# A change to a kernel

A Trainium2 kernel in raw Bass. Each change is traced through the code before it is run; then its result is given, and at the end why.

## The inputs

From the reference program:

~~~python
D_MODEL = 1024
BATCH = 1
SEQ = 256
DEPTH = 1
BLOCK = 128
EPS = 1e-6
MLA_HEADS = 8
MLA_NOPE = 64
MLA_ROPE = 32
MLA_V = 64
MLA_KV_RANK = 256
ROPE_THETA = 10000.0
DIL_PATTERNS = ((128, 1), (512, 4), (2048, 16))
N_DIL_GROUPS = 3
DIL_HEADS = 8
DIL_HEAD_DIM = 64
N_EXPERT_GROUPS = 4
EXPERTS_PER_GROUP = 8
N_EXPERTS = N_EXPERT_GROUPS * EXPERTS_PER_GROUP
TOP_K_EXPERT = 2
D_FF_EXPERT = 256
MLA_Q_COLS = MLA_HEADS * (MLA_NOPE + MLA_ROPE)
DIL_COLS = 3 * N_DIL_GROUPS * DIL_HEADS * DIL_HEAD_DIM
GATE_COLS = 2 * D_MODEL
IN_COLS = MLA_Q_COLS + MLA_KV_RANK + MLA_ROPE + DIL_COLS + GATE_COLS
DEPTH_2 = 2
HEAD_DIM = 128
MOBA_HEADS = 4
RET_HEADS = 4
MOBA_BLOCK = 256
MOBA_TOPK = 3
MOBA_QCHUNK = 32
RET_CHUNK = 128
CONV_WIDTH = 3
PEER_HEADS = 8
PEER_NKEYS = 128
PEER_NEXPERTS = PEER_NKEYS * PEER_NKEYS
PEER_TOPK = 16
PEER_DKEY = 256
PEER_TOKCHUNK = 128
N_EVEN = (DEPTH_2 + 1) // 2
N_ODD = DEPTH_2 // 2
MOBA_W = MOBA_HEADS * HEAD_DIM
RET_W = RET_HEADS * HEAD_DIM
def setup_inputs(seed=0):
    out = dict(first_inputs(seed))
    for name, value in second_inputs(seed + 1).items():
        if name != "x":
            out[name + "_2"] = value
    return out
def setup_inputs(seed=0):
    import zlib
    import numpy as np
    out = dict(_drawn_inputs(seed))
    spreads = {}
    factors = {'b_gate': 8.0,
     'q_norm_mla': 5.386,
     'k_norm_mla': 4.509,
     'q_norm_dil': 8.0,
     'b_router_group': 24.736,
     'b_router_expert': 3.621,
     'norm_ffn_2': 5.43,
     'final_norm_2': 8.004}
    for name, (base, spread) in spreads.items():
        noise = np.random.default_rng([zlib.crc32(name.encode()), seed]).standard_normal(out[name].shape)
        drawn = base * np.exp(spread * noise) if base else spread * noise
        out[name] = jnp.asarray(drawn.astype(out[name].dtype))
    for name, factor in factors.items():
        out[name] = (out[name] * factor).astype(out[name].dtype)
    return out
~~~

## The kernel

This version passes the check below. Parts that the changes do not touch are left out, as marked.

~~~python
from contextlib import ExitStack
import numpy as np
import concourse.bass as bass
from concourse import mybir
P = 128
F32 = mybir.dt.float32
I32 = mybir.dt.int32
U32 = mybir.dt.uint32
ALU = mybir.AluOpType
ACT = mybir.ActivationFunctionType
X = mybir.AxisListType.X
EPS = 1e-6
NEG = -1e30
T = 256
D = 1024
NSLOT = 6
# ... lines 17 to 21 left out
NX = 11
NTILE = 16
# ... lines 24 to 27 left out
class Signal:
    def __init__(self, sem):
        self.sem, self.n, self.now, self.plan = sem, 0, {}, None
# ... lines 31 to 37 left out
    def at(self, name):
        return self.now.get(name, 1) if self.plan is None else self.plan[name]
    def restart(self):
        self.plan, self.now, self.n = self.now, {}, 0
class Table:
# ... lines 43 to 46 left out
    def __getitem__(self, name):
        return self.now.get(name, self.missing) if self.plan is None else self.plan[name]
    def all_of(self, name):
        return (self.now if self.plan is None else self.plan).get(name, ())
# ... lines 51 to 63 left out
def build(nc, a, out):
    ctx = ExitStack()
    with ctx:
# ... lines 67 to 75 left out
        pe, ve, ac, po = signal("s_pe_done"), signal("s_dve_done"), signal("s_act_done"), signal("s_pool_done")
        landed = [signal(f"s_slot_landed{i}") for i in range(NSLOT + NX)]
# ... lines 78 to 86 left out
        hT = sb("hT", [P, 8, T])
        ring = sb("ring", [P, NSLOT, 2048])
        ident = sb("ident", [P, P])
        gain = sb("gain", [P, 2, D])
        small = sb("small", [P, 2560])
        arena = sb("arena", [P, AR])
        vecs = sb("vecs", [P, 848])
        pos_i = sb("pos_i", [P, 2], I32)
        cm = sb("causal", [P, 384])[:, :]
        banks = ctx.enter_context(nc.psum_tensor("banks", [P, 8, 512], F32))
        smallp = [0]
        def sm(*shape):
            n = int(np.prod(shape))
            v = small[:, smallp[0]:smallp[0] + n]
            smallp[0] += n
            assert smallp[0] <= 2560
            if len(shape) == 2:
                v = v.rearrange("p (a b) -> p a b", a=shape[0])
            if len(shape) == 3:
                v = v.rearrange("p (a b c) -> p a b c", a=shape[0], b=shape[1])
            return v
        def row(ap, n):
            return ap.unsqueeze(0).to_broadcast([P, n])
        def kview(w):
            return w.rearrange("(k p) n -> p k n", p=P)
        class Rings:
            def __init__(self):
# ... lines 114 to 120 stand in the diff
                b = self.bank % 8
                self.bank += 1
                if hold:
                    self.held.add(b)
                before, self.owner[b] = self.owner[b], name
                bank_of[name] = b
# ... lines 127 to 142 stand in the diff
        norms = ("attn", "ffn", "mix0", "ffn20", "mix1", "ffn21", "fin")
        gain_of = {n: i % 2 for i, n in enumerate(norms)}
        gain_src = {"attn": a["norm_attn"][0], "ffn": a["norm_ffn"][0], "mix0": a["norm_mix_2"][0],
                    "ffn20": a["norm_ffn_2"][0], "mix1": a["norm_mix_2"][1], "ffn21": a["norm_ffn_2"][1],
                    "fin": a["final_norm_2"]}
        ssn = {n: sm(2) for n in norms}
        Pj = arena[:, 0:2 * 7712].rearrange("p (c n) -> p c n", c=2)
        off = 2 * 7712
        qd = arena[:, off:off + 3072].rearrange("p (j t) -> p j t", t=T)
        kd = arena[:, off + 3072:off + 6144].rearrange("p (j t) -> p j t", t=T)
        off += 6144
        Bm = arena[:, off:off + 3 * 128 + 3 * 256]
        off += 1152
        E_of = {"mla": [arena[:, off + 256 * i:off + 256 * (i + 1)] for i in range(4)],
                "dil": [arena[:, 0:768]] + [arena[:, off + 768 * i:off + 768 * (i + 1)] for i in range(3)]}
        off += 2304
        pt_at = off
        off += 1536
        kv_all = arena[:, off:off + 2048]
        kv = kv_all.rearrange("p (c n) -> p c n", c=2)
        kv4 = kv_all.rearrange("p (c h n) -> p c h n", c=2, h=8)
        assert off + 2048 <= AR
        moba_at = arena[:, AR - 1280:AR]
        kv_at = off
        PT_of = {"mla": [arena[:, pt_at + 256 * i:pt_at + 256 * (i + 1)] for i in range(4)],
# ... lines 168 to 178 left out
        nckv = vecs[:, 0:256]
        scratch = gain[:, 0, :]
        rb = sm(36)
        rw = sm(8, 36)
        iota32, ids, iota128, ones, tri, tri32 = sm(36), sm(4), sm(P), sm(P), sm(P), sm(32)
        i32 = iota32[:, 0:32]
        posf, ang, kk_, sn, cs = sm(2), sm(2, 16), sm(2, 16), sm(2, 16), sm(2, 16)
        ssq = sm(2, 24)
        ssc = sm(2)
        mx = sm(4, 2)
        den = sm(16)
        rden = sm(8)
        rden64_of = {"mla": xn[:, 1, 0:512], "dil": scratch[:, 0:512]}
        ssd = sm(96)
        cw = sm(24)
        iota16 = sm(16)
        tops, hid = sm(2, 128), sm(2, 128)
        top3 = tops.rearrange("p c (h k) -> p c h k", h=8)
        hid3 = hid.rearrange("p c (h k) -> p c h k", h=8)
        gz = sm(4)
        def past(e, mark, *of):
            for s in of:
                if s.at(mark):
                    e.wait_ge(s.sem, s.at(mark))
# ... lines 203 to 210 stand in the diff
        def tile(e, name, n):
            s = slot_of[name]
            e.wait_ge(landed[s].sem, landed[s].at(name))
            return ring[:, s, :] if n == 0 else ring[:, s, :].rearrange("p (k c) -> p k c", k=n)
        def used(name):
            spent[name] = (pe.sem, pe.n)
        def parts(n, kn):
            per = min(max(1, 2048 // n), 4 if n == 512 else 8)
            return [(k, min(per, kn - k)) for k in range(0, kn, per)]
        def load_tiles(e, name, w, at_, c0, n, kn=8):
            for i, (k, m) in enumerate(parts(n, kn)):
                load(e, (name, c0, k), w[at_ + i])
        def product_part(e, name, c0, n, lhs, k, m, kn):
            if k == 0:
                for c in range(2):
                    rings.take((name, c0, c), hold=True)
            s = slot_of[(name, c0, k)]
            wt = ring[:, s, 0:m * n].rearrange("p (k c) -> p k c", k=m)
            e.wait_ge(landed[s].sem, landed[s].at((name, c0, k)))
            for c in range(2):
                b = bank_of[(name, c0, c)]
                before = bank_before[(name, c0, c)]
                if k == 0 and before is not None:
                    e.wait_ge(*emptied[before])
                for i in range(m):
                    r = e.matmul(banks[:, b, 0:n], lhs[:, k + i, c * P:(c + 1) * P], wt[:, i, :],
# ... lines 237 to 240 left out
            used((name, c0, k))
# ... lines 242 to 247 left out
        rings.take = take
# ... lines 249 to 251 left out
        def chunk_product(e, kind, c0, c, k):
            name, s = (kind, c0, c), slot_of[(kind, c0, k)]
            if k == 0:
                _, before = rings.take(name, hold=True)
                if before is not None:
                    e.wait_ge(*emptied[before])
            wt = ring[:, s, :].rearrange("p (k c) -> p k c", k=4)
            e.wait_ge(landed[s].sem, landed[s].at((kind, c0, k)))
            for i in range(4):
                r = e.matmul(banks[:, bank_of[name], :], hT[:, k + i, c * P:(c + 1) * P], wt[:, i, :],
                             start=(k + i == 0), stop=(k + i == 7))
            r.then_inc(pe.sem, pe.up(name))
            if c == 1:
                used((kind, c0, k))
            if k == 4:
                rings.drop(name)
        def turn(e, name, blocks):
            b, before = rings.take(name)
            if before is not None:
                e.wait_ge(*emptied[before])
            m = blocks[0].shape[1]
            for i, s in enumerate(blocks):
                r = e.transpose(banks[0:m, b, i * P:(i + 1) * P], s, ident[:, :])
            r.then_inc(pe.sem, pe.up(name))
        def act_unload(e, name, dst, src):
            e.wait_ge(pe.sem, pe.at(name))
            e.copy(dst, src).then_inc(ac.sem, ac.up(name))
            emptied[name] = (ac.sem, ac.n)
        def dve_unload(e, name, dst, src):
            e.wait_ge(pe.sem, pe.at(name))
            e.tensor_copy(dst, src).then_inc(ve.sem, ve.up(name))
# ... lines 283 to 308 left out
        def pe_turn_chunk(e, n, c, src):
            for k in (0, 4):
                turn(e, ("hT", n, c, k), [src[:, (k + i) * P:(k + i + 1) * P] for i in range(4)])
# ... lines 312 to 316 left out
            e.wait_ge(ac.sem, ac.at(("hT", n, c, 0)))
            e.wait_ge(ve.sem, ve.at(("hT", n, c, 4)))
        def sp_residual(e, n, w):
            for c0 in (0, 512):
                for k in (0, 4):
                    load(e, ("res" + n, c0, k), w[c0 // 256 + k // 4])
        def pe_residual(e, n, lhs, second, mid0, mid1, ready):
            def half(c, c0):
                name = ("res" + n, c0, "c", c)
                b, before = rings.take(name, hold=True)
                if before is not None:
                    e.wait_ge(*emptied[before])
                for k in (0, 4):
                    s = slot_of[("res" + n, c0, k)]
                    wt = ring[:, s, :].rearrange("p (k c) -> p k c", k=4)
                    e.wait_ge(landed[s].sem, landed[s].at(("res" + n, c0, k)))
                    for i in range(4):
                        r = e.matmul(banks[:, b, :], lhs[:, k + i, c * P:(c + 1) * P], wt[:, i, :],
                                     start=(k + i == 0), stop=(k + i == 7))
                    r.then_inc(pe.sem, pe.up(name))
                    if c == 1:
                        used(("res" + n, c0, k))
# ... lines 339 to 390 left out
        def groups(job):
            out_, at, col = [], 512, 0
            for p in job["parts"]:
# ... lines 394 to 396 left out
                out_[-1].append((at, p, col))
                at += p[2]
                col += p[2]
# ... lines 400 to 404 left out
        def pe_attend(e, tag, jobs, fills, fill):
# ... lines 406 to 408 left out
            for n in range(len(jobs) + 2):
                if n < len(jobs):
                    for gi, ps in enumerate(groups(jobs[n])):
                        b, before = rings.take((tag, "s", n, gi))
                        if before is not None:
# ... lines 414 to 424 left out
                if n >= 2:
# ... lines 426 to 428 left out
                    if job["oc"] == 0 and bank_before[name] is not None:
# ... lines 430 to 436 left out
        def dve_attend(e, tag, jobs, fills, fill, norm):
            E, _ = attend_at[tag]
            for n in range(len(jobs) + 2):
                if n < len(jobs):
# ... lines 441 to 444 left out
                    for gi, ps in enumerate(groups(job)):
                        b = bank_of[(tag, "s", n, gi)]
                        e.wait_ge(pe.sem, pe.at((tag, "s", n, gi)))
                        for at, p, col in ps:
                            e.scalar_tensor_tensor(E[:, i, col:col + p[2]], p[3], p[4], banks[:, b, at:at + p[2]],
# ... lines 450 to 493 left out
        def pe_pairs(e, tag, jobs, among):
            E, PT = E_of[tag], PT_of[tag]
            n_ = len(jobs) // 2
            def scores(i):
                plan = score_plan(jobs[2 * i], jobs[2 * i + 1])
                last = {b: at_ for at_, (b, _, _, _) in enumerate(plan)}
                seen = set()
                for at_, (b, h, g, col) in enumerate(plan):
                    name, part = (tag, "s", i, b), jobs[2 * i + h]["parts"][g]
                    if b not in seen:
                        seen.add(b)
                        _, before = rings.take(name)
                        if before is not None:
                            e.wait_ge(*emptied[before])
                    r = e.matmul(banks[:, bank_of[name], col:col + part[2]], part[0], part[1], start=True, stop=True)
                    if last[b] == at_:
# ... lines 510 to 519 left out
            def values(i):
                c, k, m = jobs[2 * i]["c"], i % 4, blocks_of(jobs[2 * i])
                name = (tag, "o", c)
                if k == 0:
                    _, before = rings.take(name, hold=True)
                    if before is not None:
# ... lines 526 to 545 left out
        def dve_pairs(e, tag, jobs, among):
            E = E_of[tag]
            n_ = len(jobs) // 2
            def softmax(n):
# ... lines 550 to 553 left out
                for b, h, g, col in score_plan(jobs[n - n % 2], jobs[n - n % 2 + 1]):
                    if h == n % 2:
                        name, part = (tag, "s", n // 2, b), job["parts"][g]
                        e.wait_ge(pe.sem, pe.at(name))
                        e.scalar_tensor_tensor(E[i][:, at_:at_ + part[2]], part[3], part[4],
                                               banks[:, bank_of[name], col:col + part[2]],
                                               ALU.mult, ALU.add).then_inc(ve.sem, ve.up())
                        emptied[name] = (ve.sem, ve.n)
                        at_ += part[2]
# ... lines 563 to 627 left out
        IN_AT = {c0: 2 * i for i, c0 in enumerate(IN_COLS)}
# ... lines 629 to 640 left out
        def sp_fill_step(e, c0, half):
            if c0 >= 5664 and half == 0:
                lo = c0 - 5664
                load(e, ("bias", c0), row(b_gate[lo:lo + 512], 512))
            load(e, ("in", c0, 4 * half), w_in[IN_AT[c0] + half])
# ... lines 646 to 702 left out
        def tensor_first(e):
# ... lines 704 to 757 left out
            for c in range(2):
                e.wait_ge(ve.sem, ve.at(("dil", "OT", c)))
                for c0 in (0, 512):
                    name, s = ("o_dil", c0, c), slot_of[("o_dil", c0, 0)]
                    _, before = rings.take(name)
                    if before is not None:
                        e.wait_ge(*emptied[before])
                    e.wait_ge(landed[s].sem, landed[s].at(("o_dil", c0, 0)))
                    wt = ring[:, s, :].rearrange("p (k c) -> p k c", k=4)
                    for k in range(4):
                        r = e.matmul(banks[:, bank_of[name], :], OT_of["dil"][:, k, c * P:(c + 1) * P], wt[:, k, :],
                                     start=(k == 0), stop=(k == 3))
                    r.then_inc(pe.sem, pe.up(name))
                    if c:
                        used(("o_dil", c0, 0))
# ... lines 773 to 916 left out
        def scalar_first(e):
# ... lines 918 to 923 left out
            for name, at, src in (("qn_dil", 448, "q_norm_dil"), ("kn_dil", 640, "k_norm_dil")):
                g = fetched(name)
                e.dma_start(vecs[:, at:at + 192],
                            row(a[src].rearrange("l g d -> (l g d)"), 192)).then_inc(g.sem, g.up("all", by=16))
# ... lines 928 to 934 left out
            e.wait_ge(pe.sem, pe.at(("hT", "attn", 1, 4)))
# ... lines 936 to 999 left out
        def gpsimd_first(e):
# ... lines 1001 to 1005 left out
            def bring(name, dst, src):
                g = fetched(name)
                e.dma_start(dst, src).then_inc(g.sem, g.up("all", by=16))
# ... lines 1009 to 1022 left out
            e.iota(iota32, [[1, 36]], base=0, channel_multiplier=0,
                   allow_small_or_imprecise_dtypes=True).then_inc(po.sem, po.up())
            e.iota(iota128, [[1, P]], base=0, channel_multiplier=0,
                   allow_small_or_imprecise_dtypes=True).then_inc(po.sem, po.up())
            e.iota(iota16, [[1, 16]], base=0, channel_multiplier=0,
                   allow_small_or_imprecise_dtypes=True).then_inc(po.sem, po.up())
            e.iota(ids.rearrange("p (c k) -> p c k", c=2), [[2 * P, 2], [1, 2]], base=0, channel_multiplier=2,
# ... lines 1030 to 1038 left out
        at = [0]
# ... lines 1040 to 1061 left out
        both = place(5 * D)
        xg = both[:, 0:3 * D].rearrange("p (i d) -> p i d", i=3)
        gT = both[:, 3 * D:5 * D].rearrange("p (i k t) -> p i k t", i=2, k=8)
        yb = both[:, 0:4 * D].rearrange("p (c k d) -> p c k d", c=2, k=2)
# ... lines 1066 to 1068 left out
        more = place((NX - 2) * 2048).rearrange("p (i n) -> p i n", i=NX - 2)
        homes = [ring[:, i, :] for i in range(NSLOT)] + [more[:, i, :] for i in range(NX - 2)]
# ... lines 1071 to 1081 left out
        def sp_expert(e, n, h, part, second):
            name = ("x", n, h, part)
            s, before = rings.next_slot(name)
            if before is not None:
                e.wait_ge(*spent[before])
            elif s == NSLOT + NX - 2:
                e.wait_ge(fetched("h_rows").sem, fetched("h_rows").at("all"))
                e.wait_ge(pe.sem, pe.at(("lg", 1)))
            if n < NTILE:
                src = w_x[n + NTILE * h, part]
            elif isinstance(e, Counting):
                src = w_x[0, part]
            else:
                src = w_x[bass.ds(second[h], 1), part].rearrange("a p n -> (a p) n")
            e.dma_start(slot_tile(s), src).then_inc(landed[s].sem, landed[s].up(name, by=16))
        def sp_tiles(e, lo, hi):
            second = {}
            def fetch(n, parts_):
# ... lines 1100 to 1103 left out
                for part in parts_:
                    for h in range(2):
                        sp_expert(e, n, h, part, second.get(n))
# ... lines 1107 to 1111 left out
        def pe_tiles(e, lo, hi, came):
# ... lines 1113 to 1118 left out
            def weights(n, part, m):
                out_ = []
                for h in range(2):
                    s = slot_of[("x", n, h, part)]
                    e.wait_ge(landed[s].sem, landed[s].at(("x", n, h, part)))
                    out_.append(slot_tile(s).rearrange("p (k c) -> p k c", k=m))
                return out_
            def up(n):
# ... lines 1127 to 1129 left out
                if before is not None:
                    e.wait_ge(*emptied[before])
                for part in range(2):
                    wt = weights(n, part, 4)
                    for k in range(4):
                        for h in range(2):
                            r = e.matmul(banks[H * h:H * h + H, b, :], gT[:, n % 2, 4 * part + k, H * h:H * h + H],
                                         wt[h][:, k, :], start=(part == 0 and k == 0), stop=(part == 1 and k == 3))
                    r.then_inc(pe.sem, pe.up(("up", n)))
                    for h in range(2):
                        used(("x", n, h, part))
# ... lines 1141 to 1143 left out
            def down(n):
                e.wait_ge(ac.sem, ac.at(("heT", n)))
                wt = weights(n, 2, 2)
                for hf in range(2):
                    b, before = rings.take(("down", n, hf))
                    if before is not None:
                        e.wait_ge(*emptied[before])
                    for f in range(2):
                        for h in range(2):
                            r = e.matmul(banks[H * h:H * h + H, b, :], heT[:, n % 2, f, H * h:H * h + H],
                                         wt[h][:, f, hf * 512:(hf + 1) * 512], start=(f == 0), stop=(f == 1))
                    r.then_inc(pe.sem, pe.up(("down", n, hf)))
                for h in range(2):
                    used(("x", n, h, 2))
# ... lines 1158 to 1254 left out
        def sync_moe(e):
            sp_residual(e, "ffn", a["c_w_out"])
            past(e, "first", pe, ve, ac)
            rings.widen(NSLOT + NX)
            sp_tiles(e, 0, NTILE)
            over_branch(e, count_over(e), landed, lambda: sp_tiles(e, NTILE, NT))
            rings.narrow(NSLOT)
        def tensor_moe(e):
            def ready(e, c):
                await_hT(e, "m", c)
            def second(e):
                e.wait_ge(ve.sem, ve.at(("m", 512, 1)))
                pe_turn_chunk(e, "m", 1, Pj[:, 1, 5664:6688])
                pe.mark("first")
            def router(e, c):
                b, before = rings.take(("lg", c), hold=True)
                if before is not None:
# ... lines 1272 to 1283 left out
            def bank(name):
                b, before = rings.take(name)
                if before is not None:
# ... lines 1287 to 1313 left out
        def vector_moe(e):
            past(e, "first", pe, ac)
# ... lines 1316 to 1454 left out
        def scalar_moe(e):
# ... lines 1456 to 1459 left out
            act_residual(e, "ffn", lambda e: store_rows(e, 0), nothing, lambda e: past(e, "first", pe))
# ... lines 1461 to 1487 left out
        def gpsimd_moe(e):
            past(e, "first", pe, ve, ac)
# ... lines 1490 to 1529 left out
        def sync_even(e):
            for j in (0, 1):
                for k in (0, 4):
# ... lines 1533 to 1535 left out
                    load(e, ("even", 512 * j, k), w_e[2 * j + k // 4])
            for c0, half in [(1024, 0), (1024, 1)] + FILL2:
                load(e, ("even", c0, 4 * half), w_e[c0 // 256 + half])
            for c0, k in JOIN:
                load(e, ("join", c0, k), w_e_out[c0 // 256 + k // 4])
        def pe_ret_scores(e, c):
# ... lines 1542 to 1546 left out
            for g, heads in enumerate(RET[c]):
                b, before = rings.take(("rs", c, g))
                if before is not None:
                    e.wait_ge(*emptied[before])
                for i, h in enumerate(heads):
# ... lines 1552 to 1556 left out
        def pe_ret_values(e, c):
            b, before = rings.take(("ro", c))
            if before is not None:
# ... lines 1560 to 1562 left out
            for g, heads in enumerate(RET[c]):
# ... lines 1564 to 1572 left out
        def pe_join(e, c, c0, k):
            name = ("joined", c, c0)
            if k == 0:
                _, before = rings.take(name, hold=True)
                if before is not None:
                    e.wait_ge(*emptied[before])
            s = slot_of[("join", c0, k)]
            wt = ring[:, s, :].rearrange("p (k c) -> p k c", k=4)
            e.wait_ge(landed[s].sem, landed[s].at(("join", c0, k)))
            e.wait_ge(ac.sem, ac.at(("cat", c, k)))
            for i in range(4):
                r = e.matmul(banks[:, bank_of[name], :], catT[c][:, k + i, :], wt[:, i, :],
                             start=(k + i == 0), stop=(k + i == 7))
            r.then_inc(pe.sem, pe.up(name))
            if c == 1:
                used(("join", c0, k))
# ... lines 1589 to 1595 left out
            e.wait_ge(ac.sem, ac.at(("hT", "mix0", 0, 4)))
# ... lines 1597 to 1672 left out
        def vector_even(e):
# ... lines 1674 to 1737 left out
            moment[0] = "first"
# ... lines 1739 to 1746 left out
        def scalar_even(e):
            act_turned_chunk(e, "mix0", 1)
            past(e, "moe", pe, ve, po)
            for name, dst, src in (("tab", tab, "c_rope2"), ("dec", dec, "c_decay")):
                g = fetched(name)
                e.dma_start(dst, a[src]).then_inc(g.sem, g.up("all", by=16))
# ... lines 1753 to 1793 left out
            act_texp(e, 0, 0, 0)
        def gpsimd_even(e):
            pool_rsqrt(e, ssq[:, 0, 0:4], ("rms", 0))
            pool_norm(e, "ffn20", 0)
            pool_rsqrt(e, ssq[:, 1, 0:4], ("rms", 1))
        at[0] = 0
        rows = place(NB * 2 * D).rearrange("p (i d) -> p i d", i=NB)
        qp = [place(512) for _ in range(2)]
        sc0 = [place(256) for _ in range(2)]
        sc1 = [place(256) for _ in range(8)]
        cand = place(256)
        eq = place(256)
        diag = place(NDIAG * P).rearrange("p (i n) -> p i n", i=NDIAG)
        vals = place(32).rearrange("p (j n) -> p j n", j=2)
        ti = place(32).rearrange("p (j n) -> p j n", j=2)
        iu = place(32).bitcast(U32).rearrange("p (j n) -> p j n", j=2)
        pu, pu_hi, pu_lo = [place(16).bitcast(U32) for _ in range(3)]
        eix = place(256).bitcast(U32).rearrange("p (c n) -> p c n", c=2)
        af, e1, e2 = place(16), place(16), place(16)
        gsum, grec = place(1), place(1)
        kt = place(2048).rearrange("p (j n) -> p j n", j=16)
        ub = place(D)
        yT = ub.rearrange("p (k t) -> p k t", k=8)
        bgb = place(512)
# ... lines 1818 to 1831 stand in the diff
        def put(p, *what):
            beside.setdefault(p, []).append(what)
        def norm_steps(p, n, c):
            put(p, "square", n, c)
            put(p + 1, "mean", n, c)
            put(p + 2, "normed", n, c)
        def head_steps(p, c, h):
            for i in range(8):
                put(p + i, "q", c, h, i)
            put(p + 9, "sc", c, h)
        put(2, "joined", 1)
        norm_steps(3, "ffn20", 1)
        put(6, "turn", "ffn20", 1)
        for h in range(2):
            put(8 + h, "second", h)
        for h in range(2, 8):
            put(10 if h == 2 else 16 * (h - 2) + 4, "scores", h)
        choices_at[13] = (0, 0, 2, 4)
        for j in range(3, 16):
            choices_at[16 * (j - 2) + 8] = (0, j // 8, j % 8, 3)
        put(12, "gain", "ffn21", "ffn20")
        put(SEG + 2, "keys")
        for c in range(2):
            base = SEG * (c + 1)
            norm_steps(base + 4, "mix1", c)
            put(base + 5, "edge", c)
            put(base + 7, "turn", "mix1", c)
# ... lines 1859 to 1865 stand in the diff
                put(base + at_b, "turn_b", c, hf)
            for hf in range(2):
                for k in range(8):
# ... lines 1869 to 1877 stand in the diff
            for h in range(8):
                load(e, ("wq", 0, h), w_q[0, h])
            for p in range(LAST):
# ... lines 1881 to 1894 stand in the diff
            wt = ring[:, s, :].rearrange("p (k c) -> p k c", k=8)
            e.wait_ge(landed[s].sem, landed[s].at(("wq", L, h)))
            b, before = rings.take(("q", L, h, cs_))
            if before is not None:
                e.wait_ge(*emptied[before])
            for f in range(2):
                for k in range(8):
                    r = e.matmul(banks[:, b, f * T + lo:f * T + hi], wt[:, k, f * P:(f + 1) * P], hT[:, k, lo:hi],
                                 start=(k == 0), stop=(k == 7))
            r.then_inc(pe.sem, pe.up(("q", L, h, cs_)))
            if cs_[-1] == 1:
                used(("wq", 0, h))
            b, before = rings.take(("sc", L, h, cs_))
            if before is not None:
                e.wait_ge(*emptied[before])
            g = fetched(f"kt{L}")
            e.wait_ge(g.sem, g.at("all"))
            e.wait_ge(ac.sem, ac.at(("q", L, h, cs_)))
            for c in cs_:
                for f in range(2):
                    r = e.matmul(banks[:, b, (2 * c + f) * P:(2 * c + f + 1) * P],
                                 qp[h % 2][:, f * T + c * P:f * T + (c + 1) * P], kt[:, 2 * h + f, :],
                                 start=True, stop=True)
            r.then_inc(pe.sem, pe.up(("sc", L, h, cs_)))
        def act_score(e, L, h, cs_):
            lo, hi = P * cs_[0], P * (cs_[-1] + 1)
            if h >= 2:
                e.wait_ge(pe.sem, pe.at(("sc", L, h - 2, (1,) if h < 4 else (0, 1))))
            act_unload(e, ("q", L, h, cs_), qp[h % 2].rearrange("p (f t) -> p f t", f=2)[:, :, lo:hi],
                       banks[:, bank_of[("q", L, h, cs_)], :].rearrange("p (f t) -> p f t", f=2)[:, :, lo:hi])
            e.wait_ge(pe.sem, pe.at(("sc", L, h, cs_)))
            b = bank_of[("sc", L, h, cs_)]
            if 0 in cs_:
                if h >= 2:
                    e.wait_ge(ve.sem, ve.at(("scfree", L, 0, h - 2)))
                e.copy(sc0[h % 2], banks[:, b, 0:256]).then_inc(ac.sem, ac.up(("sc", L, 0, h)))
            if 1 in cs_:
# ... lines 1932 to 1940 stand in the diff
                await_hT(e, "ffn20", 1)
                pe_score(e, 0, what[1], (1,))
            if kind == "scores":
                pe_score(e, 0, what[1], (0, 1))
            if kind == "turn":
                _, n, c = what
                e.wait_ge(ve.sem, ve.at(("xn", n, c)))
# ... lines 1948 to 1954 stand in the diff
                        e.wait_ge(*emptied[before])
                    await_hT(e, "mix1", c)
                wt = tile(e, w, 4)
                r = e.matmul(banks[:, bank_of[name], :], hT[:, k, c * P:(c + 1) * P], wt[:, k % 4, :],
                             start=(k == 0), stop=(k == 7))
                if k % 4 == 3:
                    r.then_inc(pe.sem, pe.up(name))
                    used(w)
                if k == 7:
# ... lines 1964 to 1974 stand in the diff
                name, w = ("oddres", c, hf), ("oddout", c, hf, k - k % 4)
                if k == 0:
# ... lines 1977 to 1983 stand in the diff
                    r.then_inc(pe.sem, pe.up(name))
                    used(w)
                if k == 7:
                    rings.drop(name)
            if kind == "q":
                _, c, h, i = what
                name = ("q", 1, c, h)
                if i == 0:
                    _, before = rings.take(name, hold=True)
                    if before is not None:
# ... lines 1994 to 2007 stand in the diff
                b, before = rings.take(("sc", 1, c, h))
                if before is not None:
                    e.wait_ge(*emptied[before])
                e.wait_ge(fetched("kt1").sem, fetched("kt1").at("all"))
                e.wait_ge(ac.sem, ac.at(("q", 1, c, h)))
                for f in range(2):
                    r = e.matmul(banks[:, b, f * P:(f + 1) * P], qp[h % 2][:, f * P:(f + 1) * P], kt[:, 2 * h + f, :],
                                 start=True, stop=True)
                r.then_inc(pe.sem, pe.up(("sc", 1, c, h)))
        def act_beside(e, what):
            kind = what[0]
            if kind == "second":
                act_score(e, 0, what[1], (1,))
            if kind == "scores":
                act_score(e, 0, what[1], (0, 1))
            if kind == "gain":
                e.wait_ge(ve.sem, ve.at(("xn", what[2], 1)))
                gain_fetch(e, what[1])
            if kind == "keys":
                e.wait_ge(pe.sem, pe.at(("sc", 0, 7, (0, 1))))
                g = fetched("kt1")
                e.dma_start(kt, a["c_keys"][1]).then_inc(g.sem, g.up("all", by=16))
            if kind == "square":
                _, n, c = what
                e.wait_ge(ve.sem, ve.at({"ffn20": ("joined", c, 512), "mix1": ("x", "peer", 0, c), "ffn21": ("oddres", c, 1),
                                         "fin": ("x", "peer", 1, c)}[n]))
                act_square(e, n, c)
            if kind == "turn":
# ... lines 2036 to 2042 stand in the diff
            if kind == "turn_u":
                _, c, hf = what
                e.wait_ge(ve.sem, ve.at(("edge", c)))
                act_unload(e, ("uT", c, hf), uT[:, 4 * hf:4 * hf + 4, 2:130], turned(("uT", c, hf), P, 4))
            if kind == "q" and what[3] == 7:
                _, c, h, _ = what
                e.wait_ge(pe.sem, pe.at(head_before(c, h)))
                act_unload(e, ("q", 1, c, h), qp[h % 2][:, 0:2 * P], banks[:, bank_of[("q", 1, c, h)], 0:2 * P])
            if kind == "sc":
                _, c, h = what
                if c:
                    e.wait_ge(ve.sem, ve.at(("scfree", 0, 1, h)))
                else:
                    e.wait_ge(ve.sem, ve.at(("scfree", 1, 0, h - 2) if h >= 2 else ("scfree", 0, 0, h + 6)))
                act_unload(e, ("sc", 1, c, h), sc1[h] if c else sc0[h % 2], banks[:, bank_of[("sc", 1, c, h)], 0:2 * P])
        def dve_beside(e, what):
            kind = what[0]
            if kind == "joined":
                for c0 in (0, 512):
                    dve_joined(e, what[1], c0)
            if kind == "mean":
                _, n, c = what
                e.wait_ge(ac.sem, ac.at(("sq", n, c)))
                dve_mean(e, ssn[n][:, c:c + 1], D, ("ms", n, c))
            if kind == "normed":
                dve_normed(e, what[1], what[2])
            if kind == "turn":
                dve_turned_chunk(e, what[1], what[2])
            if kind == "edge":
                c = what[1]
                if c:
                    e.wait_ge(ac.sem, ac.at(("uT", 0, 1)))
# ... lines 2075 to 2084 stand in the diff
                emptied[name] = (ve.sem, ve.n)
            if kind == "conv":
                _, c, k = what
                g = fetched("conv")
                e.wait_ge(g.sem, g.at("all"))
                e.wait_ge(ac.sem, ac.at(("uT", c, k // 4)))
                chain(e, ve)
                e.tensor_scalar(yT[:, k, :], uT[:, k, 0:128], cw[:, k:k + 1], None, ALU.mult).then_inc(ve.sem, ve.up())
                for i in (1, 2):
                    e.wait_ge(ve.sem, ve.n)
                    e.scalar_tensor_tensor(yT[:, k, :], uT[:, k, i:i + 128], cw[:, 8 * i + k:8 * i + k + 1],
                                           yT[:, k, :], ALU.mult, ALU.add).then_inc(ve.sem, ve.up())
            if kind == "turn_b":
                _, c, hf = what
                name = ("bT", c, hf)
                y = yT[:, 4 * hf:4 * hf + 4, :]
                e.wait_ge(pe.sem, pe.at(name))
                chain(e, ve)
                e.tensor_tensor(y, y, turned(name, P, 4), ALU.mult).then_inc(ve.sem, ve.up(("y", c, hf)))
                emptied[name] = (ve.sem, ve.n)
            if kind == "out" and what[3] == 7:
                _, c, hf, _ = what
                name = ("oddres", c, hf)
                v = x[:, c, 512 * hf:512 * hf + 512]
                e.wait_ge(pe.sem, pe.at(name))
# ... lines 2110 to 2112 left out
        def dve_choose(e, L, c, h):
# ... lines 2114 to 2133 left out
            e.wait_ge(ac.sem, ac.at(("sc", L, c, h)))
# ... lines 2135 to 2154 left out
            for s_, src, dst in ((0, pu_hi, e1), (1, pu_lo, e2)):
                chain(e, ve)
                step(e.tensor_copy(af, src))
# ... lines 2158 to 2172 left out
            step(e.scalar_tensor_tensor(e1, e1, 128.0, e2, ALU.mult, ALU.add))
            yield
            chain(e, ve)
            step(e.tensor_scalar(eix[:, c, 16 * h:16 * h + 16], e1, float(128 * 128 * L), None, ALU.add),
                 ("eix", L, c, h))
            yield
            step(e.tensor_reduce(gsum, tv, X, ALU.add))
            yield
            chain(e, ve)
            step(e.reciprocal(grec, gsum))
            yield
            chain(e, ve)
            step(e.tensor_scalar(tv, tv, grec, None, ALU.mult), ("gate", L, c, h))
        def act_texp(e, L, c, h):
            e.wait_ge(ve.sem, ve.at(("texp", L, c, h)))
            e.activation(top3[:, c, h, :], e1, ACT.Exp).then_inc(ac.sem, ac.up(("texp", L, c, h)))
        def pe_position(e, p):
            for what in beside.get(p, ()):
                pe_beside(e, what)
            if p % 2 and p >= 3:
                for m in (p - 3, p - 2):
                    if m < LAST and not on_dve(m):
                        pe_value(e, m)
        def last_on_pe(m):
            end = m - m % SEG + SEG - 1
# ... lines 2198 to 2204 stand in the diff
                    if before is not None:
                        e.wait_ge(*emptied[before])
            e.wait_ge(ac.sem, ac.at(("diag", m)))
            for hf in range(2):
                r = e.matmul(banks[:, bank_of[("acc", L, c, hf)], :], diag[:, diag_of[m], :],
                             rows[:, m % NB, D + hf * 512:D + (hf + 1) * 512], start=first, stop=last)
            r.then_inc(pe.sem, pe.up(("v", m)))
            if last:
                for hf in range(2):
                    rings.drop(("acc", L, c, hf))
        def dve_position(e, p, choices):
            moment[0] = p
            if p < LAST:
                L, c, h, k = SLOTS[p]
                b = p % NB
                e.wait_ge(row_in[b].sem, row_in[b].at(("uv", p)))
                u = rows[:, b, 0:D]
                e.tensor_tensor_reduce(u, u, xn[:, c, :], 1.0, 0.0, ALU.mult, ALU.add,
                                       hid3[:, c, h, k:k + 1]).then_inc(ve.sem, ve.up(("u", p)))
            if p % 2 == 0 and 0 <= p - 2 < LAST:
                L, c, h, k = SLOTS[p - 2]
                hv = hid3[:, c, h, k:k + 2]
                e.wait_ge(ve.sem, ve.at(("gate", L, c, h)))
                e.wait_ge(ac.sem, ac.at(("gelu", p - 2)))
                e.tensor_tensor(hv, hv, top3[:, c, h, k:k + 2], ALU.mult).then_inc(ve.sem, ve.up(("w", p - 2)))
# ... lines 2230 to 2233 left out
            if p % SEG == 3 and p > 3:
                dve_collect(e, p - 4)
            for what in beside.get(p, ()):
                dve_beside(e, what)
            if p in choices_at:
                L, c, h, rate = choices_at[p]
# ... lines 2240 to 2245 left out
        def dve_collect(e, m):
            L, c, _, _ = SLOTS[m]
            e.wait_ge(pe.sem, pe.at(("v", last_on_pe(m))))
# ... lines 2249 to 2254 left out
        def act_position(e, p):
            if p % 2 and p < LAST:
                L, c, h, k = SLOTS[p - 1]
# ... lines 2258 to 2260 left out
            if p % 2 == 0 and 0 <= p - 2 < LAST:
                e.wait_ge(ve.sem, ve.at(("w", p - 2)))
                for m in (p - 2, p - 1):
                    if not on_dve(m):
                        L, c, h, k = SLOTS[m]
                        e_before = diag_before[m]
                        if e_before is not None:
# ... lines 2268 to 2270 left out
            for what in beside.get(p, ()):
# ... lines 2272 to 2275 left out
        diag_of = {m: i % NDIAG for i, m in enumerate(on_pe)}
        diag_before = {m: on_pe[i - NDIAG] if i >= NDIAG else None for i, m in enumerate(on_pe)}
        def pool_ask(e, m):
            L, c, h, k = SLOTS[m]
# ... lines 2280 to 2297 left out
        def pool_peer(e):
# ... lines 2299 to 2301 left out
            for p in range(LAST):
                if p + AHEAD < LAST:
                    pool_ask(e, p + AHEAD)
                for what in beside.get(p, ()):
# ... lines 2306 to 2325 left out
        def vector(e):
            vector_first(e)
            ve.mark("first")
# ... lines 2329 to 2333 left out
        def scalar(e):
            scalar_first(e)
            ac.mark("first")
# ... lines 2337 to 2342 left out
        def gpsimd(e):
            gpsimd_first(e)
            po.mark("first")
# ... lines 2346 to 2351 left out
        for part in (sync, tensor, vector, scalar, gpsimd):
            part(count)
# ... lines 2354 to 2398 left out
def kernel(**inputs):
# ... lines 2400 to 2420 left out
    w_q = np.asarray(data.pop("peer_w_q_2"))
    data["c_w_q"] = np.stack([by_tiles(w_q[i], range(0, 2048, 256), 256, 8) for i in range(2)])
# ... lines 2423 to 2431 left out
    outs = [nc.dram_tensor(f"out_{i}_dram", shape, mybir.dt.from_np(np.dtype(dt)), kind="ExternalOutput").ap()
            for i, (shape, dt) in enumerate(_OUTS)]
# ... lines 2434 to 2436 left out
~~~

## The check

Each version is built for the chip and then run in the instruction-level simulator with its race detector on. The run must end, and the outputs must be finite and agree with the reference within bounds. A version can fail by a data race, a semaphore race, a deadlock, NaN or inf, wrong values, a read of memory that it has not written, or a refusal by the build. The simulator fills memory that was never written with NaN and refuses most reads of bytes that still belong to an earlier tile.

## Change 1, to the kernel above

~~~diff
--- before.py
+++ after.py
@@ -114,7 +114,7 @@
                 self.restart()
             def restart(self):
                 self.bank, self.held, self.owner = 0, set(), [None] * 8
-                self.slot, self.tile, self.slots = 0, [None] * (NSLOT + NX), NSLOT
+                self.slot, self.tile, self.slots = 0, [None] * (NSLOT + NX), range(NSLOT)
             def take(self, name, hold=False):
                 while self.bank % 8 in self.held:
                     self.bank += 1
@@ -127,16 +127,18 @@
                 return b, before
             def drop(self, name):
                 self.held.discard(bank_of[name])
-            def next_slot(self, name):
-                s = self.slot % self.slots
-                self.slot += 1
+            def next_slot(self, name, place=None):
+                s = place
+                if place is None:
+                    s = self.slots[self.slot % len(self.slots)]
+                    self.slot += 1
                 before, self.tile[s] = self.tile[s], name
                 slot_of[name] = s
                 return s, before
             def widen(self, n):
-                self.slot, self.slots = self.slot % self.slots, n
+                self.slot, self.slots = self.slot % len(self.slots), range(n)
             def narrow(self, n):
-                self.slot, self.slots = 0, n
+                self.slot, self.slots = 0, range(n)
         bank_of = table(0)
         rings = Rings()
         mhalf = sm(64)
@@ -203,8 +205,8 @@
         def chain(e, s):
             if s.n:
                 e.wait_ge(s.sem, s.n)
-        def load(e, name, src):
-            s, before = rings.next_slot(name)
+        def load(e, name, src, place=None):
+            s, before = rings.next_slot(name, place)
             if before is not None:
                 e.wait_ge(*spent[before])
             e.dma_start(ring[:, s, 0:src.shape[1]], src).then_inc(landed[s].sem, landed[s].up(name, by=16))
@@ -1818,14 +1820,24 @@
         uT = place(8 * 130).rearrange("p (k t) -> p k t", k=8)
         table_uv = a["c_rows"]
         row_in = [signal(f"s_row_landed{i}") for i in range(NB)]
-        SLOTS = [(L, c, h, k) for L in range(2) for c in range(2) for h in range(8) for k in range(16)]
+        HEADS = {(0, 0): range(8), (0, 1): range(8), (1, 0): range(8), (1, 1): range(7, -1, -1)}
+        SLOTS = [(L, c, h, k) for L in range(2) for c in range(2) for h in HEADS[L, c] for k in range(16)]
         SEG = 128
         moments = table(())
         LAST = len(SLOTS)
         w_q, w_odd, w_odd_out = a["c_w_q"], a["c_odd_w_in"], a["c_odd_w_out"]
         def on_dve(m):
             return m // SEG in (1, 2) and m % 4 == 3
-        OB = (("cg", 0), ("hx", 0), ("cg", 1), ("hx", 1), ("bg", 0), ("bg", 1))
+        OB = ((("cg", 0), ("hx", 0), ("bg", 0), ("cg", 1), ("hx", 1), ("bg", 1)),
+              (("bg", 1), ("cg", 1), ("hx", 1), ("cg", 0), ("hx", 0), ("bg", 0)))
+        part_at = {(c, *part): j for c in range(2) for j, part in enumerate(OB[c])}
+        KEPT = {("hx", 1, 4): 3, ("bg", 1, 0): 4, ("bg", 1, 4): 5}
+        KEPT_Q = {4: 4, 5: 5, 6: 3, 7: None}
+        def odd_tile(c, j, k):
+            part = (*OB[c][j], k)
+            return ("odd", "both", *part) if part in KEPT else ("odd", c, j, k)
+        def q_tile(c, h):
+            return ("wq", 1, "both", h) if h in KEPT_Q else ("wq", 1, c, h)
         OCOL = {"bg": 0, "cg": 1024, "hx": 2048}
         beside = {}
         choices_at = {0: (0, 0, 1, 5)}
@@ -1859,7 +1871,7 @@
             for j in range(6):
                 for k in range(8):
                     put(base + 9 + 8 * j + k, "in", c, j, k)
-            for hf, at_u, at_b in ((0, 26, 50), (1, 42, 58)):
+            for hf, at_u, at_b in ((0, 26, 34), (1, 50, 58)) if c == 0 else ((1, 34, 42), (0, 50, 58)):
                 put(base + at_u, "turn_u", c, hf)
                 for k in range(4):
                     put(base + at_u + 2 + k, "conv", c, 4 * hf + k)
@@ -1869,9 +1881,9 @@
                     put(base + 60 + 8 * hf + k, "out", c, hf, k)
             norm_steps(base + 76, "ffn21", c)
             put(base + 79, "turn", "ffn21", c)
-            for h in range(8):
-                head_steps(base + (81, 91)[h] if h < 2 else base + SEG + 16 * (h - 2) - 2, c, h)
-                choices_at[base + (100, 112)[h] if h < 2 else base + SEG + 16 * (h - 2) + 8] = (1, c, h, 3)
+            for i, h in enumerate(HEADS[1, c]):
+                head_steps(base + (81, 91)[i] if i < 2 else base + SEG + 16 * (i - 2) - 2, c, h)
+                choices_at[base + (100, 112)[i] if i < 2 else base + SEG + 16 * (i - 2) + 8] = (1, c, h, 3)
         put(2 * SEG + 20, "gain", "fin", "mix1")
         norm_steps(3 * SEG + 4, "fin", 0)
         def sync_peer(e):
@@ -1881,14 +1893,19 @@
                 for what in beside.get(p, ()):
                     if what[0] == "in" and what[3] % 4 == 0:
                         _, c, j, k = what
-                        col = OCOL[OB[j][0]] + 512 * OB[j][1]
-                        load(e, ("odd", c, j, k), w_odd[col // 256 + k // 4])
+                        part, hf = OB[c][j]
+                        kept = KEPT.get((part, hf, k))
+                        if kept is None or c == 0:
+                            if kept == 3:
+                                rings.narrow(3)
+                            load(e, odd_tile(c, j, k), w_odd[(OCOL[part] + 512 * hf) // 256 + k // 4], kept)
                     if what[0] == "out" and what[3] % 4 == 0:
                         _, c, hf, k = what
                         load(e, ("oddout", c, hf, k), w_odd_out[2 * hf + k // 4])
                     if what[0] == "q" and what[3] == 0:
                         _, c, h, _ = what
-                        load(e, ("wq", 1, c, h), w_q[1, h])
+                        if c == 0 or h not in KEPT_Q:
+                            load(e, q_tile(c, h), w_q[1, h], KEPT_Q.get(h))
         def pe_score(e, L, h, cs_):
             lo, hi = P * cs_[0], P * (cs_[-1] + 1)
             s = slot_of[("wq", L, h)]
@@ -1932,9 +1949,9 @@
                 e.copy(sc1[h], banks[:, b, 256:512]).then_inc(ac.sem, ac.up(("sc", L, 1, h)))
             emptied[("sc", L, h, cs_)] = (ac.sem, ac.n)
         def head_before(c, h):
-            if h >= 2:
-                return "sc", 1, c, h - 2
-            return ("sc", 1, 0, h + 6) if c else ("sc", 0, h + 6, (0, 1))
+            if c:
+                return ("sc", 1, 1, h + 2) if h < 6 else ("sc", 1, 0, h)
+            return ("sc", 1, 0, h - 2) if h >= 2 else ("sc", 0, h + 6, (0, 1))
         def pe_beside(e, what):
             kind = what[0]
             if kind == "second":
@@ -1948,7 +1965,7 @@
                 pe_turn_chunk(e, n, c, xn[:, c, :])
             if kind == "in":
                 _, c, j, k = what
-                name, w = ("O", c, j), ("odd", c, j, k - k % 4)
+                name, w = ("O", c, j), odd_tile(c, j, k - k % 4)
                 if k == 0:
                     _, before = rings.take(name, hold=True)
                     if before is not None:
@@ -1964,11 +1981,11 @@
                     rings.drop(name)
             if kind == "turn_u":
                 _, c, hf = what
-                e.wait_ge(ve.sem, ve.at(("O", c, 2 * hf + 1)))
+                e.wait_ge(ve.sem, ve.at(("O", c, part_at[c, "hx", hf])))
                 turn(e, ("uT", c, hf), [ub[:, 512 * hf + i * P:512 * hf + (i + 1) * P] for i in range(4)])
             if kind == "turn_b":
                 _, c, hf = what
-                e.wait_ge(ac.sem, ac.at(("O", c, 4 + hf)))
+                e.wait_ge(ac.sem, ac.at(("O", c, part_at[c, "bg", hf])))
                 turn(e, ("bT", c, hf), [bgb[:, i * P:(i + 1) * P] for i in range(4)])
             if kind == "out":
                 _, c, hf, k = what
@@ -1977,7 +1994,8 @@
                     _, before = rings.take(name, hold=True)
                     if before is not None:
                         e.wait_ge(*emptied[before])
-                    e.wait_ge(ve.sem, ve.at(("y", c, 1)))
+                    for part in range(2):
+                        e.wait_ge(ve.sem, ve.at(("y", c, part)))
                 wt = tile(e, w, 4)
                 r = e.matmul(banks[:, bank_of[name], :], yT[:, k, :], wt[:, k % 4, :], start=(k == 0), stop=(k == 7))
                 if k % 4 == 3:
@@ -1994,14 +2012,14 @@
                         e.wait_ge(*emptied[before])
                     if h == 0:
                         await_hT(e, "ffn21", c)
-                wt = tile(e, ("wq", 1, c, h), 8)
+                wt = tile(e, q_tile(c, h), 8)
                 f = i // 4
                 for k in (2 * (i % 4), 2 * (i % 4) + 1):
                     r = e.matmul(banks[:, bank_of[name], f * P:(f + 1) * P], wt[:, k, f * P:(f + 1) * P],
                                  hT[:, k, c * P:(c + 1) * P], start=(k == 0), stop=(k == 7))
                 if i == 7:
                     r.then_inc(pe.sem, pe.up(name))
-                    used(("wq", 1, c, h))
+                    used(q_tile(c, h))
                     rings.drop(name)
             if kind == "sc":
                 _, c, h = what
@@ -2036,7 +2054,7 @@
                 act_turned_chunk(e, what[1], what[2])
             if kind == "in" and what[3] == 7:
                 _, c, j, _ = what
-                kind_, hf = OB[j]
+                kind_, hf = OB[c][j]
                 if kind_ != "hx":
                     dst = bgb if kind_ == "bg" else ub[:, 512 * hf:512 * hf + 512]
                     act_unload(e, ("O", c, j), dst, banks[:, bank_of[("O", c, j)], :])
@@ -2075,10 +2093,10 @@
                     e.tensor_copy(uT[:, :, 0:2], uT[:, :, 128:130]).then_inc(ve.sem, ve.up(("edge", c)))
                 else:
                     e.memset(uT[:, :, 0:2], 0.0).then_inc(ve.sem, ve.up(("edge", c)))
-            if kind == "in" and what[3] == 7 and OB[what[2]][0] == "hx":
+            if kind == "in" and what[3] == 7 and OB[what[1]][what[2]][0] == "hx":
                 _, c, j, _ = what
-                name = ("O", c, j)
-                u = ub[:, 512 * OB[j][1]:512 * OB[j][1] + 512]
+                name, hf = ("O", c, j), OB[c][j][1]
+                u = ub[:, 512 * hf:512 * hf + 512]
                 e.wait_ge(ac.sem, ac.at(("O", c, j - 1)))
                 e.wait_ge(pe.sem, pe.at(name))
                 e.tensor_tensor(u, u, banks[:, bank_of[name], :], ALU.mult).then_inc(ve.sem, ve.up(name))
@@ -2198,7 +2216,7 @@
             return end - 1 if on_dve(end) else end
         def pe_value(e, m):
             L, c, h, k = SLOTS[m]
-            first, last = (h, k) == (0, 0), m == last_on_pe(m)
+            first, last = m % SEG == 0, m == last_on_pe(m)
             if first:
                 for hf in range(2):
                     _, before = rings.take(("acc", L, c, hf), hold=True)
~~~

### Trace

1. The hunks, in order.
- `restart`, `next_slot`, `widen`, `narrow`: `slots` becomes a range, and `place` pins a slot without advancing the counter.
- `load`: passes `place` on.
- `HEADS`, `SLOTS`: segment (1,1) runs heads 7 to 0.
- `OB`, `part_at`, `KEPT`, `KEPT_Q`, `odd_tile`, `q_tile`: part order per chunk, and tiles shared by both chunks.
- Positions of `turn_u`, `conv`, `turn_b`: `ub`, `uT`, `yT`, `bgb`.
- `head_steps`, `choices_at` follow `HEADS`.
- `sync_peer`: kept tiles are loaded only at c == 0, with `narrow(3)`.
- `head_before`: guard of `qp`.
- `pe_beside`: tile names, waits through `part_at`, two waits on "y".
- ACT and DVE "in" handlers index `OB[c]`.
- `first` becomes `m % SEG == 0`.

2. Ring, c = 0. `OB[0]` is j0 cg0, j1 hx0, j2 bg0, j3 cg1, j4 hx1, j5 bg1. Nine tiles rotate through six slots, up to (j4, k0). Tile ("hx",1,4) triggers `narrow(3)` and goes to slot 3, and ("bg",1,0) and ("bg",1,4) go to slots 4 and 5. Each load waits on `spent` of the prior occupant. Then oddout goes to slots 0, 1, 2, 0, and q heads 0 and 1 to slots 1 and 2. PE consumes in the order SP loads, so every wait points backwards.

3. Ring, segment with base 256. The c = 0 heads 2 to 7 start at 254, 270, 286, 302, 318, 334. The c = 1 "in" steps start at 265 + 8j: bg1 265–272, cg1 273–280, hx1 281–288, cg0 289, hx0 297, bg0 305–312. Rotating loads in SP order:
- q2 → 0, q3 → 1, cg1 k0 → 2, cg1 k4 → 0, hx1 k0 → 1.
- cg0 → 2, 0; hx0 → 1, 2; bg0 → 0, 1.
- oddout at 316 → 2, q6 pinned at 318, oddout at 320, 324, 328 → 0, 1, 2, q7 at 334 → 0.

No rotating load follows q7: the c = 1 heads 7 and 6 (337, 347) and 5 and 4 (382, 398) are kept. Head 3 loads at position 414 into slot 1, head 2 into slot 2, and head 1 (446) into slot 0.

4. Does a pinned load overwrite a kept tile before its second use? q4 goes to slot 4 at 286 and waits on `spent[("odd","both","bg",1,0)]`. `used` runs twice for that name, at c = 0 and at c = 1 (position 268). `Table.__getitem__` returns `self.plan[name]` after the counting pass, keyed by name, so the later write is the one kept. The setter and the creation of `spent` are left out. `spent` must be such a table, since `sync` runs before `tensor` and reads values that PE produces. The wait therefore covers position 268. Likewise q5 (slot 5, 302) follows the use at 272, and q6 (slot 3, 318) follows hx1 k4 at 288. Head 1 into slot 0 waits for the c = 1 use of q7 at 344. Each PE use precedes the PE step that needs the new tile, so no cycle forms.

5. `landed[s].at(name)` for a kept tile is recorded once and met again at the second use. For ("O", c, j), `pe.up(name)` runs twice as before, under names that stay per chunk.

6. `ub`, c = 0. ACT writes cg0 at base+16, DVE multiplies hx0 at +24 after ("O",c,j-1), and `turn_u` 0 runs at +26. cg1 (+40) and hx1 (+48) touch `ub[:, 512:1024]`. `yT` is a view of `ub` with eight k-blocks of 128, so block hf covers the same 512 columns. Conv 0–3 at +28..31 writes `ub[0:512]` after the ACT unload of uT, which follows the PE transposes. The halves are disjoint. In both orders cg sits at j−1 of its hx: (0,1), (3,4), then (1,2), (3,4).

7. `bgb`, c = 0. bg0 is written at +32 and read by PE in `turn_b` 0 at +34. bg1 is written at +56 by `act_unload`, which waits on `pe.at(("O",0,5))`. That increment sits on a later matmul, and the Trainium skill, "TensorE: Matmul & The Clock Gate", states that matmuls complete in program order. The transposes at +34 are thereby finished.

8. `bgb`, c = 1. bg1 is written at +16 and read at +42. bg0 (j5) has its matmuls at +49..56 and is unloaded at +56, after PE passed +42, and `turn_b` 0 runs at +58. hx1 finishes at +32, ahead of `turn_u` 1 at +34. hx0 finishes at +48, ahead of `turn_u` 0 at +50. Conv 4–7 at +36..39 precedes the DVE multiply at +42, which has `chain`.

9. `uT` edge at c = 1. DVE copies columns 128:130 after `ac.at(("uT", 0, 1))`, still the last uT unload of c = 0. ACT waits on ("edge", c) before overwriting. The c = 0 conv reads of `uT` lie earlier on DVE, and the edge increment covers them as far as printed. The reuse of `ub` by c = 1 waits on later PE marks than the c = 0 "out" matmuls.

10. "out" needs both y halves. For c = 1 half 0 comes last, and the loop now waits on both.

11. `qp` guard. Suspicion: for c = 1, h = 7 the wait is ("sc",1,0,7), parity 1. That q7 of c = 0 runs 334–341 and its sc runs at 343. The c = 1 head 7 runs 337–344 with the ACT unload at 344, after 343. On ACT the order is q unload 341, sc unload 343, q unload 344, sc at 346, with no backward wait. Head 6 waits on ("sc",1,0,6) at 327. Heads below 6 wait on h+2, the previous user of that parity. Before, head 0 waited on c = 0 head 6, so the new timing at 343/344 is tighter but consistent.

12. `await_hT` at `h == 0`. The diff context shows `if h == 0: await_hT(e, "ffn21", c)` unchanged. For c = 1 the first head is now 7, at base+81 = 337. The `turn` of "ffn21" chunk 1 is at base+79 = 335: PE transposes, then ACT and DVE copy into `hT[:, :, 128:256]`. At 337 PE reads `hT[:, 0:2, 128:256]` with no `await_hT`, which now comes only at head 0, position 462.

13. Does another wait close it? At 337, i == 0 waits on `emptied[before]` of a bank taken up to eight takes earlier, not one of the two turn banks taken just before. The tile's landed wait concerns a DMA only. At 335 and 336 PE runs c = 0 q7 steps and `pe_value`, which at odd p waits on `ac.at(("diag", m))`. At 335 that covers m = 332, 333, whose diag ACT makes at 334, before its turn copy at 335. At 337 `beside` runs before `pe_value`. The q7 step of c = 0 at 337 has only a landed wait. So the matmul at 337 reads `hT` k = 0, 1 unordered against ACT's copy ("hT","ffn21",1,0). Lines 1994 to 2007 stand in the diff in full, so no hidden wait lies there.

14. Remaining places. `first` at `m % SEG == 0` matches the first slot of each segment, and m = 384 is not on DVE. The `sc1[h]` wait ("scfree",0,1,7) is needed at 346; when L0 c1 choices run is partly left out, but segment (0,1) ends at 255.

15. Weighing. The ring, `bgb`, `ub` and `qp` changes close. The read of `hT` chunk 1 by head 7 at position 337 has no ordering to the ACT write of position 335, on every schedule. `hT` holds written "mix1" data, so no unwritten read arises, and wrong values would come only later. The forecast is a data race on `hT`.

Verdict before the run: it fails with a data race (chance of passing: 8 in 100).

### Result

The version failed with a data race.

~~~text
RaceCondition: Single-core race (core 0)
WRITE(hT) without proper synchronization with prior op READ(hT) which is PE instruction #2669, but this WRITE is only synchronized with PE instructions through #2656.
Prior Instruction I-5007 :  PE Matmult wait:S[s_slot_landed0]>=464 out=[dt.float32@banks_set+1536:[[4096, 128], [1, 128]]] in=[dt.float32@hT_set+128:[[2048, 128], [1, 128]], dt.float32@ring_set:[[12288, 128], [1, 128]]] start_tensor_calc=True stop_tensor_calc=False tile_size=(128, 128) tile_position=(0, 0) 
Current Instruction I-13130 : ACT TensorCopy wait:S[s_pe_done]>=809 out=[dt.float32@hT_set+128:[[2048, 128], [256, 4], [1, 128]]] in=[dt.float32@banks_set+512:[[4096, 128], [1, 512]]]  update:S[s_act_done]++1
~~~

## Trying a fix

Steps 12 and 13 found it: Matmult #2669 is head 7's first read of `hT` chunk 1 (offset 128, weights in slot 0), and the ACT TensorCopy I-13130 is the turn copy, ordered only through PE #2656. `await_hT` must precede whichever head runs first in `HEADS[1, c]`.

~~~diff
--- before.py
+++ after.py
@@ -2011,5 +2011,5 @@
                     if before is not None:
                         e.wait_ge(*emptied[before])
-                    if h == 0:
+                    if h == HEADS[1, c][0]:
                         await_hT(e, "ffn21", c)
                 wt = tile(e, q_tile(c, h), 8)
~~~

At position 337 PE now waits for both turn copies, ACT's and DVE's, before head 7 reads `hT`; later heads follow in PE order. Chunk 0 keeps head 0. The copies need only the transposes of position 335, already issued on PE, so no cycle is expected. The remaining risk is a second fault in the left-out parts of `dve_choose`, `pool_ask` or `act_position` under the reversed heads, which the first race could have hidden. Chance of passing: 85 in 100.

The patched version passed the check.

The run confirms the cure for the check; the patched version was not run on a chip. The new condition moves the existing `await_hT` call, with its waits on ACT and on DVE, to the first head that reads the chunk, adds no order beyond what that head's reads need, and gives up nothing of the change. The `def` line of `await_hT` is left out; that it makes these two waits is read from the two printed lines `ac.at(("hT", n, c, 0))` and `ve.at(("hT", n, c, 4))`. The second fault feared in the left-out `dve_choose`, `pool_ask` or `act_position` did not appear. No run tested the change's other hunks alone, so none is proven by itself.

## Why change 1 failed

The rule is from the Trainium skill, "Trainium Architecture — The Big Picture": engines synchronize only through semaphores, so PE needs a wait on ACT's copy before its first read of the turned chunk. In the earlier kernel head 0 came first in both chunks, and the test `h == 0` put that wait there.

A chip would be exposed too, since PE can read the older "mix1" contents of `hT` (not run).

The trace in hindsight. Steps 12 and 13 decided it, with the right cause and pair. The message confirms step 3's slot 0 for q7, and shows the matmul writing bank 3 while ACT reads bank 1, which fits step 13's claim about `emptied[before]`.

Step 3 has a false sentence, "No rotating load follows q7": four follow, heads 3, 2, 1, 0 at 414, 430, 446, 462, into slots 1, 2, 0, 1.

Step 4 inferred the behaviour of `spent` from left-out lines, and step 14 left the timing of the L0 choices open. The patched version keeps both unchanged and passes, which settles them for the check only. The trace named no second fault, and the run showed none.

To carry over. When a change reorders a loop over heads or parts, find each wait guarded by a literal index such as `h == 0` and check that it still falls on the first trip that reads the buffer, including in unchanged context lines.
